# A change to a kernel

A Trainium2 kernel in Tile. Each change is traced through the code before it is run; then its result is given, and at the end why.

## The inputs

From the reference program:

~~~python
D_MODEL = 1024
BATCH = 1
SEQ = 256
DEPTH = 1
ATT_HEADS = 8
ATT_HEAD_DIM = 128
ATT_WIDTH = ATT_HEADS * ATT_HEAD_DIM
MOBA_BLOCK = 256
MOBA_TOPK = 3
Q_CHUNK = 128
ROPE_THETA = 500000.0
ROPE_DIM = ATT_HEAD_DIM // 4
GDN_HEADS = 8
GDN_KDIM = 128
GDN_VDIM = 128
GDN_KWIDTH = GDN_HEADS * GDN_KDIM
GDN_VWIDTH = GDN_HEADS * GDN_VDIM
CONV_WIDTH = 4
GDN_CHUNK = 64
EPS = 1e-6
NEG = -1e30
IN_SPLITS = [ATT_WIDTH, ATT_WIDTH, ATT_WIDTH, ATT_WIDTH,
             GDN_KWIDTH, GDN_KWIDTH, GDN_VWIDTH, GDN_VWIDTH,
             GDN_HEADS, GDN_HEADS,
             D_MODEL, D_MODEL]
IN_COLS = int(sum(IN_SPLITS))
IN_OFFSETS = [int(o) for o in np.cumsum(IN_SPLITS)[:-1]]
PLE_DIM = 256
MLA_HEADS = 8
MLA_NOPE_DIM = 64
MLA_ROPE_DIM = 32
MLA_V_DIM = 64
Q_LORA_RANK = 384
KV_LORA_RANK = 256
SB_HEADS = 8
SB_HEAD_DIM = 64
MLA_WIDTH = MLA_HEADS * MLA_V_DIM
SB_WIDTH = SB_HEADS * SB_HEAD_DIM
MIX_WIDTH = MLA_WIDTH + SB_WIDTH
ROPE_THETA_2 = 10000.0
Q_BLOCK = 128
def setup_inputs(seed=0):
    out = dict(first_inputs(seed))
    for name, value in second_inputs(seed + 1).items():
        if name != "x":
            out[name + "_2"] = value
    return out
def setup_inputs(seed=0):
    import zlib
    import numpy as np
    out = dict(_drawn_inputs(seed))
    spreads = {}
    factors = {'b_router_2': 2.797, 'b_gu_2': 8.0, 'b_dn_2': 8.0, 'g_ple_2': 22.497}
    for name, (base, spread) in spreads.items():
        noise = np.random.default_rng([zlib.crc32(name.encode()), seed]).standard_normal(out[name].shape)
        drawn = base * np.exp(spread * noise) if base else spread * noise
        out[name] = __import__('jax').numpy.asarray(drawn.astype(out[name].dtype))
    for name, factor in factors.items():
        out[name] = (out[name] * factor).astype(out[name].dtype)
    return out
~~~

## The kernel

This version passes the check below. Parts that the changes do not touch are left out, as marked.

~~~python
from contextlib import ExitStack
import concourse.bass as bass
import concourse.tile as tile
from concourse import mybir
from concourse._compat import with_exitstack
F32 = mybir.dt.float32
F32R = mybir.dt.float32r
I32 = mybir.dt.int32
U32 = mybir.dt.uint32
AF = mybir.ActivationFunctionType
ALU = mybir.AluOpType
AX = mybir.AxisListType
P = 128
S = 256
D = 1024
NEG = -1e30
EPS = 1e-6
LEVELS = (2, 4, 8, 16, 32, 64)
def _consts():
    import numpy as np
    r = np.arange(P)[:, None]
    c = np.arange(P)[None, :]
# ... lines 23 to 46 left out
    off, at = {}, 0
# ... lines 48 to 52 left out
_CARR, _COFF = _consts()
@with_exitstack
def tile_net(ctx: ExitStack, tc: tile.TileContext, a: dict, dbg=None):
    nc = tc.nc
    V, A, G, T, SY = nc.vector, nc.scalar, nc.gpsimd, nc.tensor, nc.sync
    dbg = dbg or {}
    cst = ctx.enter_context(tc.tile_pool(name="cst", bufs=1))
    st = ctx.enter_context(tc.tile_pool(name="st", bufs=1))
    sm = ctx.enter_context(tc.tile_pool(name="sm", bufs=4))
    hres = cst.tile([P, 2, D], F32, name="hres")
# ... lines 63 to 65 left out
    ctab = [cst.tile([P, cuts[i + 1] - cuts[i]], F32, name=f"C{i}") for i in range(2)]
    SY.dma_start(ctab[0], a["const"][:, :cuts[1]])
    def cc(k):
        o, n = _COFF[k]
        i = max(i for i in range(3) if cuts[i] <= o)
        return ctab[i][:, o - cuts[i]:o - cuts[i] + n]
    ident = cc("ident")
    RAW, HL = 3, 2
# ... lines 74 to 76 left out
    def load(src, kc, n, pool=None):
        if pool is None:
            i = count[0] % sum(n_ for _, n_ in raws)
            count[0] += 1
            pool, nb = raws[0] if i < raws[0][1] else raws[1]
        else:
            pool, nb = pool
        raw = pool.tile([P, 2048], F32, name="raw", bufs=nb)
        SY.dma_start(raw[:, :kc * n].rearrange("p (k n) -> p k n", k=kc), src.rearrange("(k p) n -> p k n", p=P))
        return raw
    def piece(src, kc, n, raw=None):
        if raw is None:
            raw = load(src, kc, n)
        i = count[1] % sum(n_ for _, n_ in parts)
        count[1] += 1
        pool, nb = parts[0] if i < parts[0][1] else parts[1]
        hi = pool.tile([P, 2048], F32R, name="whi", bufs=nb)
        lo = pool.tile([P, 2048], F32R, name="wlo", bufs=nb)
        m = kc * n
        split(hi[:, :m], lo[:, :m], raw[:, :m])
        v = lambda t: t[:, :m].rearrange("p (k n) -> p k n", k=kc)
        return v(hi), v(lo)
    def rows_piece(W, i, pool=None):
        nh, k0 = i // 2, (i % 2) * 4
        return load(W[k0 * P:(k0 + 4) * P, nh * 512:(nh + 1) * 512], 4, 512, pool)
    def proj_rows(pp, w, W, xh, xl, evac, raw=(), wide=2, name="pm"):
        pcs = []
        for i in range(4):
            r_ = raw[i] if i < len(raw) else rows_piece(W, i)
            if i < wide:
                hi, lo = r_ if isinstance(r_, tuple) else piece(None, 4, 512, r_)
                pcs.append([(hi[:, k], lo[:, k]) for k in range(4)])
            else:
                pcs.append([])
                for q in range(2):
                    h_ = w.tile([P, 2, 512], F32R, name="w4")
                    l_ = w.tile([P, 2, 512], F32R, name="w4")
                    split(h_, l_, r_[:, q * 1024:(q + 1) * 1024].rearrange("p (k n) -> p k n", k=2))
                    pcs[-1] += [(h_[:, k], l_[:, k]) for k in range(2)]
        for t in range(2):
            ts = slice(t * P, (t + 1) * P)
            for nh in range(2):
                ps = pp.tile([P, 512], F32, name=name)
                for k in range(8):
                    hi, lo = pcs[2 * nh + k // 4][k % 4]
                    T.matmul(ps, xh[:, k, ts], hi, start=k == 0, stop=False)
                    T.matmul(ps, xh[:, k, ts], lo, start=False, stop=False)
                    T.matmul(ps, xl[:, k, ts], hi, start=False, stop=k == 7)
                evac(t, nh, ps)
    def proj_tok_g(pp, w, xh, xl, nk, n, evac, raw=None):
        ps = [pp.tile([P, 512], F32, name="pm") for _ in range(2)]
# ... lines 128 to 142 left out
    def proj_tok_first(pp, w, xh, xl, n, evac, between, raw=(None, None)):
        step = 2048 // n
        pcs = [piece(w[k0 * P:min(k0 + step, 8) * P], min(step, 8 - k0), n, raw[k0 // step]) for k0 in (0, step)]
        for t in range(2):
            ts = slice(t * P, (t + 1) * P)
            ps = pp.tile([P, 512], F32, name="pm")
# ... lines 149 to 156 left out
    def proj_T_g(pp, w, xh, xl, nk, evac, raw=None):
        ps = [pp.tile([P, 512], F32, name="pm") for _ in range(2)]
# ... lines 159 to 174 left out
    def drain(g):
        for _ in g:
            pass
    def proj_tok(*x):
        drain(proj_tok_g(*x))
    def proj_T(*x):
        drain(proj_T_g(*x))
# ... lines 182 to 201 left out
    class Pool:
        def __init__(self, pool, **bufs):
            self.pool, self.bufs = pool, bufs
        def tile(self, shape, dt, name):
            return self.pool.tile(shape, dt, name=name, bufs=self.bufs[name])
    class Pair:
        def __init__(self, w):
            self.t = [w.tile([P, 4, S], F32R, name="w4") for _ in range(2)]
        def __getitem__(self, key):
            _, c, sl = key if len(key) == 3 else (*key, slice(None))
            return self.t[c // 4][:, c % 4, sl]
        def part(self, c0, n, sl=slice(None)):
            assert c0 // 4 == (c0 + n - 1) // 4
            return self.t[c0 // 4][:, c0 % 4:c0 % 4 + n, sl]
    class View:
        def __init__(self, pair, c0):
            self.p, self.c0 = pair, c0
        def __getitem__(self, key):
            return self.p[(key[0], key[1] + self.c0) + tuple(key[2:])]
    def rsqrt(ss, n, scale, eps, name):
        t = sm.tile([P, 16], F32, name="rs_t")
        r = sm.tile([P, 16], F32, name=name)
        V.tensor_scalar(t[:, :n], ss, scale, eps, ALU.mult, ALU.add)
        G.tensor_tensor(r[:, :n], t[:, :n], cc("nhalf")[:, :n], ALU.pow)
        return r
    def transpose(out, in_):
        k = in_.shape[0]
        T.transpose(out, in_, ident[:k, :k])
    def bc(ap, n):
        return ap[:, :, None].broadcast_to([ap.shape[0], ap.shape[1], n])
    def bm(ap, n):
        return ap[:, None, :].broadcast_to([ap.shape[0], n, ap.shape[1]])
    def split(hi, lo, src):
        A.copy(hi, src)
        V.tensor_sub(lo, src, hi.bitcast(F32))
    vT = cst.tile([P, 8 + P], F32, name="vT")
    voff = {"pre_norm_w": 0}
    v0 = cst.tile([8, P], F32, name="vrow0")
    SY.dma_start(v0, a["pre_norm_w"].rearrange("o (c p) -> (o c) p", p=P))
    SY.dma_start(hres[:, 1], xsrc[:, 1])
    def vec(n, i=0):
        return vT[:, voff[n] + i:voff[n] + i + 1]
    def vecs(n, i, k):
        return vT[:, voff[n] + i:voff[n] + i + k]
    def norm_T(wk, pm, x, gname, xh, xl, tiles=(0, 1)):
        for t in tiles:
            ss = sm.tile([P, 1], F32, name="n_ss")
            u = wk.tile([P, D], F32, name="w4")
# ... lines 250 to 252 left out
            for b in range(2):
                ps = pm.tile([P, 4, P], F32, name="pm")
                for j in range(4):
                    transpose(ps[:, j], u[:, (4 * b + j) * P:(4 * b + j + 1) * P])
                uT = wk.tile([P, 4, P], F32, name="w2")
# ... lines 258 to 260 left out
    def softmax_T(wk, pm, heads, qT, kT, scale, normalise, res):
        rsum = sm.tile([P, 2, 4], F32, name="sf_r")
        p1 = wk.tile([P, 4, 256], F32, name="w4")
        p0 = wk.tile([P, 4, 256], F32, name="w4")
        for t in range(2):
# ... lines 266 to 268 left out
            ssum = sm.tile([P, 4], F32, name="sf_s")
            mx = sm.tile([P, 4], F32, name="sf_m")
            for b in range(t + 1):
                ps = pm.tile([P, per, kn], F32, name="pm")
# ... lines 273 to 286 left out
        PT = []
        dst = [wk.tile([P, 4, P], F32, name="w2") for _ in range(3)]
        for i, (pr, k0) in enumerate(((p0, 0), (p1, 0), (p1, P))):
            ps = pm.tile([P, 4, P], F32, name="pm")
# ... lines 291 to 296 left out
    def rope(wk, dst, src, cos2, sin2, nh):
        t1 = wk.pool.tile([P, 8, 32], F32, name="rp1", bufs=2)[:, :nh]
        t2 = wk.pool.tile([P, 8, 32], F32, name="rp2", bufs=2)[:, :nh]
        V.tensor_tensor(t1, src, bm(cos2, nh), ALU.mult)
        V.tensor_tensor(t2[:, :, 0:16], src[:, :, 16:32], bm(sin2[:, 0:16], nh), ALU.mult)
        V.tensor_tensor(t2[:, :, 16:32], src[:, :, 0:16], bm(sin2[:, 16:32], nh), ALU.mult)
        V.tensor_tensor(dst, t1, t2, ALU.add)
    keep = Pool(ctx.enter_context(tc.tile_pool(name="keep", bufs=1)), w4=4)
    with ExitStack() as c1:
        wk = c1.enter_context(tc.tile_pool(name="wk", bufs=1))
        pp = c1.enter_context(tc.tile_pool(name="pp", bufs=4, space=bass.MemoryType.PSUM))
        pm = c1.enter_context(tc.tile_pool(name="ps", bufs=4, space=bass.MemoryType.PSUM))
        NB = {"w4": 18, "w2": 16, "w1": 4}
# ... lines 310 to 312 left out
        ps = pm.tile([P, P], F32, name="pm")
        transpose(ps[:, :8], v0)
        V.tensor_copy(vT[:, :8], ps[:, :8])
        xh = Pair(w)
        xl = Pair(w)
        norm_T(w, pm, x, "pre_norm_w", xh, xl)
        ctab.append(wk.tile([P, cuts[3] - cuts[2]], F32, name="C2"))
# ... lines 320 to 325 left out
        vr = wk.tile([P, P], F32, name="vrow1")
        at = 0
# ... lines 328 to 333 left out
        ps = pm.tile([P, P], F32, name="pm")
        transpose(ps[:, :at], vr[:at])
        V.tensor_copy(vT[:, 8:8 + at], ps[:, :at])
        gdnw = wk.tile([P, 1], F32, name="gdnw")
        V.tensor_scalar(gdnw, vec("gdn_norm_w"), 0.5, None, ALU.mult)
        cos2 = wk.tile([P, 2, 2, 16], F32, name="cos2")
        sin2 = wk.tile([P, 2, 2, 16], F32, name="sin2")
        c2f = cos2.rearrange("p t a b -> p t (a b)")
        s2f = sin2.rearrange("p t a b -> p t (a b)")
        def angles():
            posi = sm.tile([P, 2], I32, name="posi", bufs=1)
            SY.dma_start(posi, a["positions_2"].rearrange("o (t p) -> p (o t)", p=P))
            posf = sm.tile([P, 2], F32, name="posf", bufs=1)
            V.tensor_copy(posf, posi)
            ang = sm.tile([P, 2, 16], F32, name="ang", bufs=1)
            kk = sm.tile([P, 2, 16], F32, name="angk", bufs=1)
            V.tensor_tensor(ang, bc(posf, 16), bm(cc("inv2"), 2), ALU.mult)
            MAGIC = 12582912.0
            TWO_PI = 6.283185307179586
# ... lines 353 to 355 left out
            PI = 3.1415925
# ... lines 357 to 369 left out
        alog = wk.tile([P, 8], F32, name="alog")
        dtb = wk.tile([P, 8], F32, name="dtb")
        SY.dma_start(alog, a["a_log"].broadcast_to([P, 8]))
        SY.dma_start(dtb, a["dt_bias"].broadcast_to([P, 8]))
        bet = wk.tile([P, 2, 8], F32, name="bet")
        gg = wk.tile([P, 2, 8], F32, name="gg")
        expG = wk.tile([P, 2, 8], F32, name="expG")
        nexpG = wk.tile([P, 8], F32, name="nexpG")
        kdf = wk.tile([P, 8], F32, name="kdf")
        hbet = wk.tile([P, 2, 8], F32, name="hbet")
        def decays():
            hi, lo = piece(w_in[:, 8192:8208], 8, 16)
            ps = pp.tile([16, 256], F32, name="pm")
# ... lines 383 to 387 left out
            bt = w.tile([P, 256], F32, name="w1")
            A.copy(bt[:16], ps)
            yield 1.0
            ps = pm.tile([P, 2, 16], F32, name="pm")
# ... lines 392 to 397 left out
            ea = sm.tile([P, 8], F32, name="ea")
            A.activation(ea, alog, AF.Exp)
            sp = sm.tile([P, 2, 8], F32, name="sp")
# ... lines 401 to 406 left out
            ps = pm.tile([P, 4, 8], F32, name="pm")
# ... lines 408 to 410 left out
            Gc = sm.tile([P, 8], F32, name="Gc")
# ... lines 412 to 417 left out
        def conv_half(hh, res):
            for i in range(3):
                cv = w.tile([P, 4, S], F32, name="w4")
                def ev(b, ps, i=i, cv=cv):
                    xpad = wk.tile([P, 2, 260], F32, name="xpad", bufs=2)
# ... lines 423 to 432 left out
                    th = w.tile([P, 2, S], F32, name="w2")
# ... lines 434 to 442 left out
        def four(f):
            ps = pm.tile([P, 4, P], F32, name="pm")
            for j in range(4):
                f(j, ps[:, j])
            return ps
        def heads4(l, r):
            return four(lambda j, o: T.matmul(o, l(j), r(j), start=True, stop=True))
        def gdn_half(hh, cq, ck, cv):
            hs = slice(hh * 4, hh * 4 + 4)
            KQ = [w.tile([P, 4, 2, P], F32, name="w4") for _ in range(2)]
            KT = w.tile([P, 4, S], F32, name="w4")
            vb = w.tile([P, 2, 4, P], F32, name="w4")
            kdec = w.tile([P, 4, P], F32, name="w2")
            MT, QK, TT, Ts = [], [], [], []
            for t in range(2):
                ts = slice(t * P, (t + 1) * P)
                dm = w.tile([P, 4, P], F32, name="w2")
                gl = w.tile([P, 4, P], F32, name="w2")
# ... lines 461 to 467 left out
                for nm, src, sc in (("q", cq, P ** -0.5), ("k", ck, None)):
                    dst = tk[nm] = w.tile([P, 4, P], F32, name="w2")
                    ps = four(lambda j, o: transpose(o, src[:, j, ts]))
                    sq = w.tile([P, 4, P], F32, name="w2")
                    A.activation(sq, ps, AF.Square)
                    ss = sm.tile([P, 4], F32, name="l_ss")
# ... lines 474 to 479 left out
                kb = w.tile([P, 4, P], F32, name="w2")
# ... lines 481 to 490 left out
                mq = w.tile([P, 4, 2, P], F32, name="w4")
                for b in range(2):
                    ps = pm.tile([P, 2, 2, P], F32, name="pm")
# ... lines 494 to 499 left out
                tt = w.tile([P, 4, P], F32, name="w2")
# ... lines 501 to 504 left out
                tn = w.tile([P, 4, P], F32, name="w2")
# ... lines 506 to 509 left out
            for li, s in enumerate(LEVELS):
                ev = [Ts[t].rearrange("p h (b o s) -> p h b o s", o=2, s=s)[:, :, :, 0] for t in range(2)]
                ys, pss = [], []
                for t in range(2):
                    ps = pm.tile([P, 4, 64], F32, name="pm")
                    for j in range(4):
                        T.matmul(ps[:, j], MT[t][:, j], ev[t][:, j], start=True, stop=True)
                    y = w.tile([P, 4, 64], F32, name="w1")
# ... lines 518 to 520 left out
                if s == 64:
                    for t in range(2):
                        ps = pm.tile([P, 4, 64], F32, name="pm")
# ... lines 524 to 527 left out
                for t in range(2):
                    ps = pm.tile([P, 4, 64], F32, name="pm")
# ... lines 530 to 533 left out
                for t in range(2):
                    ps = four(lambda j, o: transpose(o, Ts[t][:, j]))
                    tt = w.tile([P, 4, P], F32, name="w2")
# ... lines 537 to 539 left out
            vn = [w.tile([P, 4, P], F32, name="w2") for _ in range(2)]
            st_ = w.tile([P, 4, P], F32, name="w2")
# ... lines 542 to 547 left out
            o = w.tile([P, 2, 4, P], F32, name="w4")
# ... lines 549 to 551 left out
            R = w.tile([P, 4, P], F32, name="w2")
# ... lines 553 to 564 left out
            oT = w.tile([P, 4, S], F32, name="w4")
            oTb[hh] = oT
            for t in range(2):
                sq = w.tile([P, 4, P], F32, name="w2")
                A.activation(sq, o[:, t], AF.Square)
                ss = sm.tile([P, 4], F32, name="l_ss")
# ... lines 571 to 578 left out
        def attn_proj(hh, tok):
            for i, nm in enumerate("qkv"):
                z = w.tile([P, 2, 4, P], F32, name="w4")
                def ev(t, ps, z=z, nm=nm):
                    p3 = ps.rearrange("p (h d) -> p h d", h=4)
                    A.copy(z[:, t], p3)
                    if nm != "v":
                        rope(w, z[:, t, :, 0:32], p3[:, :, 0:32], cc("cosa")[:, t * 32:t * 32 + 32],
                             cc("sina")[:, t * 32:t * 32 + 32], 4)
                base = i * 1024 + hh * 512
                yield from proj_tok_g(pp, w_in[:, base:base + 512], xh, xl, 8, 512, ev)
                tok[nm] = z
        def attn_half(hh, tok):
            qk = {}
            for nm in "qk":
                d = w.tile([P, 4, S], F32, name="w4")
# ... lines 595 to 601 left out
            PT, _ = res[0]
            oT = w.tile([P, 4, S], F32, name="w4")
# ... lines 604 to 608 left out
            ps = pm.tile([P, 4, P], F32, name="pm")
# ... lines 610 to 614 left out
        def z_half(base, hh, res):
            sz = w.tile([P, 4, S], F32, name="w4")
            def ev(b, ps):
                th = w.tile([P, 2, S], F32, name="w2")
                A.activation(th, ps, AF.Tanh, scale=0.5)
                V.scalar_tensor_tensor(sz[:, 2 * b:2 * b + 2], th, 1.0, ps, ALU.add, ALU.mult)
            yield from proj_T_g(pp, w_in[:, base + hh * 512:base + hh * 512 + 512], xh, xl, 8, ev)
            res.append(sz)
        def gate_half(br, hh, res):
            gt = w.tile([P, 4, S], F32, name="w4")
            def ev(b, ps):
                A.activation(gt[:, 2 * b:2 * b + 2], ps, AF.Tanh, scale=0.5)
            base = 8208 + br * 1024 + hh * 512
            yield from proj_T_g(pp, w_in[:, base:base + 512], xh, xl, 8, ev)
            res.append(gt)
        sza, szb, gates = [], [], []
# ... lines 631 to 652 left out
        mg = [w.tile([P, 4, S], F32, name="w4") for _ in range(2)]
        for br, (sz, wn) in enumerate(((sza, "w_branch_a"), (szb, "w_branch_b"))):
# ... lines 655 to 658 left out
            for hh in range(2):
                def ev(b, ps, br=br, hh=hh):
                    g = gates[br * 2 + hh][:, 2 * b:2 * b + 2]
                    m = mg[hh][:, 2 * b:2 * b + 2]
                    if br == 0:
                        V.scalar_tensor_tensor(m, g, 1.0, ps, ALU.add, ALU.mult)
                    else:
                        V.scalar_tensor_tensor(g, g, 1.0, ps, ALU.add, ALU.mult)
                        V.tensor_tensor(m, m, g, ALU.add)
# ... lines 668 to 674 left out
        pnw = w.tile([P, D], F32, name="w4")
        SY.dma_start(pnw, a["post_norm_w"].broadcast_to([P, D]))
        oo = [w.tile([P, D], F32, name="w4") for _ in range(2)]
        ssq = sm.tile([P, 2, 2], F32, name="po_ss")
        def ev(t, nh, ps):
            o = oo[t][:, nh * 512:nh * 512 + 512]
            A.copy(o, ps)
            j = w.tile([P, 512], F32, name="w2")
# ... lines 683 to 685 left out
            s1 = sm.tile([P, 1], F32, name="po_s1")
# ... lines 687 to 692 left out
        xh = Pair(keep)
        xl = Pair(keep)
# ... lines 695 to 699 left out
        cq = w.tile([P, 2, 384], F32, name="w4")
        ckv = w.tile([P, 2, 288], F32, name="w4")
        kr = sm.tile([P, 2, 1, 32], F32, name="kr", bufs=1)
        lh = Pair(w)
        ll = Pair(w)
        qtok = [w.tile([P, 8, 96], F32, name="w4") for _ in range(2)]
        ktok = [w.tile([P, 8, 96], F32, name="w4") for _ in range(2)]
        vm = w.tile([P, 2, 8, 64], F32, name="w4")
        om = w.tile([P, 2, 8, 64], F32, name="w4")
        osb = w.tile([P, 2, 8, 64], F32, name="w4")
        def latent(src, n, c0_, gname):
            for t in range(2):
# ... lines 712 to 715 left out
                sq = w.tile([P, 512], F32, name="w2")
                ss = sm.tile([P, 1], F32, name="n_ss")
# ... lines 718 to 722 left out
                ps = pm.tile([P, 4, P], F32, name="pm")
                for j in range(m):
                    transpose(ps[:, j], sq[:, j * P:(j + 1) * P])
                uT = w.tile([P, 4, P], F32, name="w2")
# ... lines 727 to 729 left out
        def lora(g):
            def ev(t, ps):
                p3 = ps.rearrange("p (h d) -> p h d", h=4)
                q3 = qtok[t][:, 4 * g:4 * g + 4]
                A.copy(q3[:, :, 0:64], p3[:, :, 0:64])
                rope(w, q3[:, :, 64:96], p3[:, :, 64:96], c2f[:, t], s2f[:, t], 4)
            yield from proj_tok_g(pp, a["w_uq_2"][0][:, g * 384:(g + 1) * 384], lh, ll, 3, 384, ev)
            def ev2(t, ps):
                p3 = ps.rearrange("p (h d) -> p h d", h=4)
                A.copy(ktok[t][:, 4 * g:4 * g + 4, 0:64], p3[:, :, 0:64])
                A.copy(vm[:, t, 4 * g:4 * g + 4], p3[:, :, 64:128])
            yield from proj_tok_g(pp, a["w_ukv_2"][0][:, g * 512:(g + 1) * 512], View(lh, 4), View(ll, 4), 2, 512, ev2)
        def mla(g):
            qT = w.tile([P, 4, S], F32, name="w4")
            kT = w.tile([P, 4, S], F32, name="w4")
            for src, dst in ((qtok, qT), (ktok, kT)):
                for t in range(2):
                    ps = pm.tile([P, 4, P], F32, name="pm")
# ... lines 748 to 754 left out
            for t in range(2):
                ps = pm.tile([P, 4, 64], F32, name="pm")
# ... lines 757 to 761 left out
        SC = 64 ** -0.5
        def stick(g, qsT, ksT, vs):
            sp0 = w.tile([P, 4, S], F32, name="w4")
            sp1 = w.tile([P, 4, P], F32, name="w2")
            ls0 = w.tile([P, 4, S], F32, name="w4")
            ls1 = w.tile([P, 4, P], F32, name="w2")
            parts = []
            for par in range(2):
                rs = slice(64 * par, 64 * par + 64)
                z0 = pm.tile([P, 2, S], F32, name="pm")
                z1 = pm.tile([P, 2, P], F32, name="pm")
# ... lines 773 to 776 left out
                for z, sp, ls in ((z0, sp0[:, hs], ls0[:, hs]), (z1, sp1[:, hs], ls1[:, hs])):
# ... lines 778 to 780 left out
                    zz = w.tile([P, 2, S], F32, name="w2")[:, :, :z.shape[2]]
# ... lines 782 to 792 left out
            for b in range(2):
                ps = pm.tile([P, 2, S], F32, name="pm")
# ... lines 795 to 799 left out
            ps = pm.tile([P, 4, P], F32, name="pm")
# ... lines 801 to 807 left out
            for t in range(2):
                ps = pm.tile([P, 4, 64], F32, name="pm")
# ... lines 810 to 818 left out
        def fill2():
# ... lines 820 to 824 left out
            qsT = w.tile([P, 4, S], F32, name="w4")
            ksT = w.tile([P, 4, S], F32, name="w4")
            vs = w.tile([P, 2, 512], F32, name="w4")
# ... lines 828 to 839 left out
        for t in range(2):
            ts = slice(t * P, (t + 1) * P)
            for src, c0_, gname in ((om, 0, "g_out_mla_2"), (osb, 4, "g_out_sb_2")):
                sf = src[:, t].rearrange("p h d -> p (h d)")
                sq = w.tile([P, 512], F32, name="w2")
                ss = sm.tile([P, 1], F32, name="n_ss")
# ... lines 846 to 848 left out
                ps = pm.tile([P, 4, P], F32, name="pm")
                for j in range(4):
                    transpose(ps[:, j], sq[:, j * P:(j + 1) * P])
                uT = w.tile([P, 4, P], F32, name="w2")
# ... lines 853 to 856 left out
    def plain(i, which, k):
        return which and i < 30 and i != DBL + 1 and (k == 2 or (i % 2 and k == 0))
    raw2 = ctx.enter_context(tc.tile_pool(name="raw2", bufs=1))
    raws.append((raw2, RAW2))
    parts.append((raw2, 1))
    NE = 32
    NJ = 15
    wgu = a["w_gu_2"].rearrange("o e d f -> (o e d) f")
    wdn = a["w_dn_2"].rearrange("o e d f -> (o e d) f")
    wo.append(rows_piece(a["w_o_2"][0], 3))
    def pieces(places):
        for i in range(len(places) + 1):
            if i < len(places):
                r = places[i]["row"]()
                for k in range(8):
                    yield wgu[bass.ds(r + k * P, P)], 1, 2 * D
            if i:
                r = places[i - 1]["row"]()
                for q in range(4):
                    yield wdn[bass.ds(r + q * 2 * P, 2 * P)], 2, D
    def ahead(order, n, pool=None):
        return [(load(src, kc, m, pool), kc, m) for src, kc, m in (next(order) for _ in range(n))]
    def in_register(ap):
        r = []
        def row():
            if not r:
                r.append(nc.values_load(ap, engines=[mybir.EngineType.SP], min_val=0, max_val=NE - 1) * D)
            return r[0]
        return row
    with ExitStack() as c3:
        kp = c3.enter_context(tc.tile_pool(name="kp", bufs=1))
        vm_ = kp.tile([P, 2, NE], F32, name="vm_")
        gate = kp.tile([P, 2, NE], F32, name="gate")
        sel = kp.tile([P, 2, NE], F32, name="sel")
        selp = kp.tile([P, 2, NE], F32, name="selp")
        ov = kp.tile([P, NE], F32, name="ov")
        st0 = kp.tile([P, NE], F32, name="st0")
        ce = kp.tile([P, NE], F32, name="ce")
        cnt = kp.tile([P, NE], F32, name="cnt")
        vo = kp.tile([P, 2], F32, name="vo")
        eidi = kp.tile([P, NE], I32, name="eidi")
        vp = kp.tile([P, 2, NE], F32, name="vp")
        gp = kp.tile([P, 2, NE], F32, name="gp")
        o0 = kp.tile([P, NE], F32, name="o0")
        novi = kp.tile([P, 1], I32, name="novi")
        bguT = kp.tile([P, NE, 16], F32, name="bguT")
        lgs = [kp.tile([P, NE], F32, name="lg", bufs=2) for _ in range(2)]
        m8 = [kp.tile([P, 8], F32, name="m8", bufs=2) for _ in range(2)]
# ... lines 905 to 907 left out
        DBL, NS = 16, 2
        def place(i):
            col = lambda x, y: lambda t: (x if i < NS else y)[:, t, i:i + 1]
            bias = lambda: bguT[:, i]
            v = [col(vm_, vp)] + [lambda t: vo[:, t:t + 1]] * (i == DBL)
            return dict(v=v, g=col(gate, gp), bias=lambda: bguT[:, i],
                        row=(lambda: i * D) if i < NS else in_register(eidi[0:1, i:i + 1]))
        with ExitStack() as c4:
            wk = c4.enter_context(tc.tile_pool(name="wk3", bufs=1))
            pm = c4.enter_context(tc.tile_pool(name="pm3", bufs=4, space=bass.MemoryType.PSUM))
            gmo = wk.tile([P, D], F32, name="gmo")
            SY.dma_start(gmo, a["g_moe_2"].broadcast_to([P, D]))
            brt = wk.tile([P, NE], F32, name="brt")
            SY.dma_start(brt, a["b_router_2"].broadcast_to([P, NE]))
            wr = wk.tile([P, 8, NE], F32, name="wr")
            SY.dma_start(wr, a["w_router_2"][0].rearrange("(k p) e -> p k e", p=P))
            sums = wk.tile([P, 2, P], F32, name="sums")
            SY.dma_start(sums, a["const"][:, cuts[2]:cuts[2] + 2 * P].rearrange("p (a b) -> p a b", a=2))
            ones, ustr = sums[:, 0], sums[:, 1]
            brs = [wk.tile([P, P], F32, name="br", bufs=4) for _ in range(4)]
# ... lines 928 to 933 left out
            us = [wk.tile([P, D], F32, name="u", bufs=2) for _ in range(2)]
            uTs = [wk.tile([P, 8, P], F32, name="uT", bufs=2) for _ in range(2)]
            ssq = sm.tile([P, 2, 2], F32, name="po_ss")
            def turn(t, b):
                hs = slice(b * 512, b * 512 + 512)
                V.tensor_tensor(us[t][:, hs], hres[:, t, hs], gmo[:, hs], ALU.mult)
                ps = pm.tile([P, 4, P], F32, name="pm")
# ... lines 941 to 943 left out
                sq = wk.tile([P, 512], F32, name="sq")
                A.activation(sq, hres[:, t, hs], AF.Square, accum_out=ssq[:, t, b:b + 1])
                if b:
                    s1 = sm.tile([P, 1], F32, name="po_s1")
                    V.tensor_tensor(s1, ssq[:, t, 0:1], ssq[:, t, 1:2], ALU.add)
                    rr.append(rsqrt(s1, 1, 1.0 / D, EPS, "n_r"))
            def choose(t):
                lg = lgs[t]
                ps = pm.tile([P, NE], F32, name="pm")
# ... lines 953 to 955 left out
                i8 = wk.tile([P, 8], U32, name="i8", bufs=2)
                f8 = wk.tile([P, 8], F32, name="f8", bufs=2)
# ... lines 958 to 963 left out
            for g in range(4):
                ps = pm.tile([P, P], F32, name="pm")
                transpose(ps, brs[g])
                A.copy(bguT[:, g * 8:(g + 1) * 8].rearrange("p e c -> p (e c)"), ps)
            with ExitStack() as c2b:
                pp = c2b.enter_context(tc.tile_pool(name="pp2b", bufs=4, space=bass.MemoryType.PSUM))
                def ev(t, nh, ps):
                    o = hres[:, t, nh * 512:nh * 512 + 512]
                    V.tensor_tensor(o, o, ps, ALU.add)
                    turn(t, nh)
                W = a["w_o_2"][0]
# ... lines 975 to 981 left out
            ps = pm.tile([P, 3, NE], F32, name="pm")
# ... lines 983 to 990 left out
            for t in range(2):
                uh.append(keep.tile([P, D], F32R, name="w4"))
                ul.append(keep.tile([P, D], F32R, name="w4"))
                A.activation(uh[t], us[t], AF.Copy, scale=rr[t][:, :1])
                V.scalar_tensor_tensor(ul[t], us[t], rr[t][:, :1], uh[t].bitcast(F32), ALU.mult, ALU.subtract)
        def gates():
            for t in range(2):
                nm = kp.tile([P, 1], F32, name="nm", bufs=2)
                lg = lgs[t]
                V.tensor_scalar(nm, m8[t][:, 0:1], -1.0, None, ALU.mult)
                A.activation(lg, lg, AF.Exp, bias=nm)
                V.tensor_tensor(lg, lg, sel[:, t], ALU.mult)
                sg = kp.tile([P, 1], F32, name="sg", bufs=2)
                V.tensor_reduce(sg, lg, AX.X, ALU.add)
                V.reciprocal(sg, sg)
                V.tensor_scalar(gate[:, t], lg, sg, None, ALU.mult)
            yield
        def changes():
            w1 = lambda nm: kp.tile([P, NE], F32, name=nm)
            most, mi, mf = kp.tile([P, 8], F32, name="most"), kp.tile([P, 8], U32, name="mi"), kp.tile([P, 1], F32, name="mf")
            x, n0 = w1("x"), w1("n0")
            V.tensor_copy(x, cnt)
            V.memset(x[:, :NS], -1.0)
            V.max(most, x)
            V.max_index(mi, most, x)
            V.tensor_copy(mf, mi[:, 0:1])
            V.tensor_scalar(o0, iota32, mf, None, ALU.is_equal)
            V.tensor_scalar(n0, o0, -1.0, 1.0, ALU.mult, ALU.add)
            V.tensor_scalar(x, iota32, -1.0, float(DBL), ALU.mult, ALU.add)
            V.tensor_tensor(x, x, o0, ALU.mult)
            V.tensor_tensor(x, x, iota32, ALU.add)
            V.tensor_copy(x[:, DBL:DBL + 1], mf)
            V.tensor_copy(eidi, x)
            yield
            for src, dst, own in ((vm_, vp, vo), (gate, gp, None)):
                x2 = kp.tile([P, 2, NE], F32, name="x2")
                V.tensor_tensor(x2, src, bm(o0, 2), ALU.mult)
                e = kp.tile([P, 2], F32, name="e", bufs=2)
                V.tensor_reduce(e, x2, AX.X, ALU.add)
                V.tensor_tensor(dst, src, bm(n0, 2), ALU.mult)
                for t in range(2):
                    V.scalar_tensor_tensor(dst[:, t], o0, src[:, t, DBL:DBL + 1], dst[:, t], ALU.mult, ALU.add)
                V.tensor_copy(dst[:, :, DBL], e)
                if own:
                    V.tensor_scalar(own, e, -64.0, None, ALU.add)
                yield
            x3 = wk.tile([P, NE, 16], F32, name="y", bufs=2)
            V.tensor_tensor(x3, bguT, bc(o0, 16), ALU.mult)
            e = kp.tile([P, 16], F32, name="e16")
            V.tensor_reduce(e, x3.rearrange("p e c -> p c e"), AX.X, ALU.add)
            V.tensor_tensor(x3, bc(o0, 16), bm(bguT[:, DBL], NE), ALU.mult)
            V.tensor_tensor(bguT, bguT, bc(n0, 16), ALU.mult)
            V.tensor_tensor(bguT, bguT, x3, ALU.add)
            V.tensor_copy(bguT[:, DBL], e)
            yield
        def overflow():
            V.tensor_scalar(ov, cnt, 64.0, None, ALU.is_gt)
            V.tensor_tensor(st0, ov, o0, ALU.mult)
            V.scalar_tensor_tensor(ov, cnt, 128.0, ov, ALU.is_gt, ALU.add)
            V.scalar_tensor_tensor(ov, cnt, 192.0, ov, ALU.is_gt, ALU.add)
            V.tensor_tensor(ov, ov, st0, ALU.subtract)
            cs = [ce, kp.tile([P, NE], F32, name="cs")]
            V.tensor_copy(cs[1], ov)
            for i in range(5):
                s_, d_ = cs[(i + 1) % 2], cs[i % 2]
                n = 1 << i
                V.tensor_copy(d_[:, :n], s_[:, :n])
                V.tensor_tensor(d_[:, n:], s_[:, n:], s_[:, :NE - n], ALU.add)
            yield
            V.tensor_copy(novi, ce[:, NE - 1:NE])
            V.tensor_tensor(st0, ce, ov, ALU.subtract)
            yield
        wk = c3.enter_context(tc.tile_pool(name="wk4", bufs=1))
        ph = c3.enter_context(tc.tile_pool(name="ph", bufs=4, space=bass.MemoryType.PSUM))
        pm = c3.enter_context(tc.tile_pool(name="pm4", bufs=4, space=bass.MemoryType.PSUM))
        def gather(bs):
            vs = [v for b in bs for v in b["v"]]
            nb = len(vs)
            dd = wk.tile([P, 2, 2, 64], F32R, name="dd", bufs=1)
# ... lines 1070 to 1072 left out
            xs = wk.tile([P, 8, 2, 2, 64], F32R, name="xs", bufs=2)
            for i, b in enumerate(bs):
                b["xs"] = xs[:, :, i] if len(b["v"]) == 1 else xs.rearrange("p c a b s -> p c a (b s)")
            for b in range(4):
                ps = pm.tile([P, 2, 2, 2, 64], F32, name="pm")
# ... lines 1078 to 1088 left out
        def scatter_rows(b):
            dg = wk.tile([P, 2, 2, 64], F32, name="dg", bufs=1)
# ... lines 1091 to 1095 left out
            ps = pm.tile([P, 2, P], F32, name="pm")
            for t in range(2):
                transpose(ps[:, t], dg[:, t].rearrange("p a s -> p (a s)"))
            dgT = wk.tile([P, 2, P], F32, name="dgT", bufs=5)
# ... lines 1100 to 1102 left out
        def activation(b):
            n = len(b["v"])
            m = 8 // n
            for z in range(n):
                gl = []
                for i in range(2):
                    ps = pm.tile([P, m, 64 * n], F32, name="pm")
                    for c_ in range(m):
                        h = b["hs"][i][:, (z * m + c_) * P:(z * m + c_ + 1) * P]
                        if n == 1:
                            T.matmul(ps[:, c_], h, cc("fold"), start=True, stop=True)
                        else:
                            transpose(ps[:, c_], h)
                    g = wk.tile([P, m, 64 * n], F32, name="sw", bufs=3)
                    V.tensor_tensor(g, ps, bc(b["bias"]()[:, i * 8 + z * m:i * 8 + z * m + m], 64 * n), ALU.add)
                    if i:
                        V.tensor_scalar(g, g, 7.0, -7.0, ALU.min, ALU.max)
                    else:
                        V.tensor_scalar(g, g, 7.0, None, ALU.min)
                        A.activation(g, g, AF.Silu, scale=1.702)
                    gl.append(g)
                    yield
                g, l = gl
                V.scalar_tensor_tensor(g, l, 1.0, g, ALU.add, ALU.mult)
                act = wk.tile([P, m, 2, 64 * n], F32R, name="act", bufs=2)
                A.activation(act[:, :, 0], g, AF.Copy, scale=1 / 1.702)
                V.scalar_tensor_tensor(act[:, :, 1], g, 1 / 1.702, act[:, :, 0].bitcast(F32), ALU.mult, ALU.subtract)
                b["act"].append(act)
                yield
        def combine(bs):
            ys, dgs = [b["y"] for b in bs], [b["dg"] for b in bs]
            for t in range(2):
                for nh in range(2):
                    ns = slice(nh * 512, nh * 512 + 512)
                    ps = pm.tile([P, 512], F32, name="pm")
                    for i, (y, dg) in enumerate(zip(ys, dgs)):
                        T.matmul(ps, dg[:, t], y[:, ns], start=i == 0, stop=i == len(ys) - 1)
                    o = hres[:, t, ns]
                    V.tensor_tensor(o, o, ps, ALU.add)
                    yield
        def bias_of(ev):
            br = wk.tile([P, 512], F32, name="sw", bufs=3)[:16, :P]
            SY.dma_start(br, a["b_gu_2"][0].rearrange("e (c p) -> e c p", p=P)[bass.ds(ev, 1)].rearrange("o c p -> (o c) p"))
            ps = pm.tile([P, 16], F32, name="pm")
            transpose(ps, br)
            bi = wk.tile([P, 16], F32, name="bie")
            V.tensor_copy(bi, ps)
            return bi
        def run(places, order, ready, more=None):
# ... lines 1152 to 1158 left out
            def nxt(plain):
                if not ready:
                    ready.extend(ahead(order, 1))
                raw, kc, n = ready.pop(0)
                if plain:
                    return [raw[:, :kc * n].rearrange("p (k n) -> p k n", k=kc)]
                return piece(None, kc, n, raw)
            def parts_of(x):
                if x.shape[-1] == 64:
                    return [(x.rearrange("p l s -> p (l s)"), 2)]
                return [(x[:, 0], 2), (x[:, 1], 1)]
            def product(out, xs, ws, k, ns, first, last):
                if len(ws) == 1:
                    ps = [(x.bitcast(F32), ws[0]) for x, _ in xs]
                else:
                    ps = [(x, w_) for x, n_ in xs for w_ in ws[:n_]]
                for j, (x, w_) in enumerate(ps):
                    T.matmul(out, x, w_[:, k, ns], start=first and not j, stop=last and j == len(ps) - 1)
            chores = []
            def chore():
                while chores:
                    try:
                        next(chores[0])
                        return
                    except StopIteration:
                        chores.pop(0)
            def flush():
                while chores:
                    chore()
            rows = gather(pairs[0])
            if more:
                chores.extend(more[-1])
            chores.append(scatter_rows(places[0]))
            done = []
            for i in range(n + 1):
                if i < n:
                    b = places[i]
                    if not i:
                        next(rows)
                    hp = [ph.tile([P, 512], F32, name="ph") for _ in range(4)]
                    for k in range(8):
                        if not i and k in (2, 4, 6):
                            next(rows)
                        ws = nxt(plain(i, 0, k))
                        x = parts_of(b["xs"][:, k])
                        for q in range(4):
                            product(hp[q], x, ws, 0, slice(q * 512, q * 512 + 512), k == 0, k == 7)
                        chore()
                    flush()
                    b["act"] = []
                    b["hs"] = [wk.tile([P, D], F32, name="hs", bufs=2) for _ in range(2)]
# ... lines 1210 to 1212 left out
                if i:
                    b = places[i - 1]
                    if i == n:
                        while len(b["act"]) < len(b["v"]):
                            chore()
                    yp = [pm.tile([P, 512], F32, name="pm") for _ in range(2)]
                    for q in range(4):
                        ws = nxt(plain(i, 1, q))
                        for k in range(2):
# ... lines 1222 to 1224 left out
                            for n_ in range(2):
                                product(yp[n_], aw, ws, k, slice(n_ * 512, n_ * 512 + 512), q + k == 0, q == 3 and k == 1)
                        for _ in range(1 + (i == n)):
                            chore()
                    b["y"] = wk.tile([P, D], F32, name="y", bufs=2)
# ... lines 1230 to 1232 left out
                if i + 1 < n:
                    chores.append(scatter_rows(places[i + 1]))
                if len(done) == 2 or done and i >= n - 1:
                    chores.append(combine(done))
                    done = []
                chores.extend(gather(p) for p in pairs if i + 2 < n and p[0] is places[i + 2])
                if more and i in more:
                    chores.append(more[i]())
            flush()
        def biases():
            bdn = wk.tile([P, D], F32, name="y", bufs=2)
            SY.dma_start(bdn[:NE], a["b_dn_2"][0])
            gT = wk.tile([P, 2, P], F32, name="dgT", bufs=5)
            ps = pm.tile([P, 2, P], F32, name="pm")
# ... lines 1247 to 1249 left out
            for t in range(2):
                for nh in range(2):
                    ns = slice(nh * 512, nh * 512 + 512)
                    ps = pm.tile([P, 512], F32, name="pm")
                    T.matmul(ps, gT[:NE, t], bdn[:NE, ns], start=True, stop=True)
                    V.tensor_tensor(hres[:, t, ns], hres[:, t, ns], ps, ALU.add)
                    yield
        def further():
# ... lines 1258 to 1261 left out
            with tc.If(nov > 0):
                with tc.For_i(0, nov) as jv:
                    ji = wk.tile([P, 2], I32, name="ji")
                    cur = wk.tile([P, 2, 2], F32, name="cur")
                    oh = wk.tile([P, NE], F32, name="oh")
                    x1 = wk.tile([P, NE], F32, name="x1")
                    bs = wk.tile([P, 2], F32, name="bs")
                    jf = wk.tile([P, 1], F32, name="jf")
# ... lines 1270 to 1288 left out
                    one = [dict(row=lambda: ej * D, v=[lambda t: cur[:, 0, t:t + 1]], g=lambda t: cur[:, 1, t:t + 1],
                                bias=lambda: bi)]
                    run(one, pieces(one), [])
            raws[:], parts[:] = both
            count[:] = [0, 2]
        big = raw2, RAW2
        pv = []
        def embed():
            w_ = load(a["w_ple_proj_2"][0], 2, D)
            pt = wk.tile([P, 2, 256], F32, name="sw", bufs=3)
            SY.dma_start(pt, a["p_2"][0, 0].rearrange("(t p) d -> p t d", p=P))
            ps = pm.tile([P, 2, 2, P], F32, name="pm")
# ... lines 1301 to 1303 left out
            pT = wk.tile([P, 2, S], F32, name="sw", bufs=3)
            V.tensor_copy(pT, ps.rearrange("p k t q -> p k (t q)"))
            yield
            hi, lo = piece(None, 2, D, w_)
            qh, ql = piece(None, 2, S, pT.rearrange("p k s -> p (k s)"))
            pv.append(wk.tile([P, 2, D], F32, name="xs", bufs=2))
            for t in range(2):
                ts = slice(t * P, (t + 1) * P)
                for nh in range(2):
                    ns = slice(nh * 512, nh * 512 + 512)
                    ps = pm.tile([P, 512], F32, name="pm")
                    for k in range(2):
                        T.matmul(ps, qh[:, k, ts], hi[:, k, ns], start=k == 0, stop=False)
                        T.matmul(ps, qh[:, k, ts], lo[:, k, ns], start=False, stop=False)
                        T.matmul(ps, ql[:, k, ts], hi[:, k, ns], start=False, stop=k == 1)
                    A.copy(pv[0][:, t, ns], ps)
                    if nh:
                        yield
        run(places, order, ready, {-1: [gates(), changes(), overflow()], 2: biases, NE - 2: embed})
# ... lines 1323 to 1325 left out
        count[1] = 0
        gate_w = [rows_piece(a["w_ple_gate_2"][0], i, big) for i in range(4)]
        gate_w[:2] = [piece(None, 4, 512, w_) for w_ in gate_w[:2]]
        further()
        gf = wk.tile([P, D], F32, name="act", bufs=2)
        SY.dma_start(gf, a["g_final_2"][None, :].broadcast_to([P, D]))
        xh = Pair(keep)
        xl = Pair(keep)
        ssq = sm.tile([P, 2, 2], F32, name="po_ss")
        rr = []
        def total(t):
            s1 = sm.tile([P, 1], F32, name="po_s1")
            V.tensor_tensor(s1, ssq[:, t, 0:1], ssq[:, t, 1:2], ALU.add)
            return rsqrt(s1, 1, 1.0 / D, EPS, "n_r")
        for t in range(2):
            ts = slice(t * P, (t + 1) * P)
            for b in range(2):
                ps = pm.tile([P, 4, P], F32, name="pm")
                for j in range(4):
                    transpose(ps[:, j], hres[:, t, (4 * b + j) * P:(4 * b + j + 1) * P])
                uT = wk.tile([P, 4, P], F32, name="sw", bufs=3)
                V.tensor_tensor(uT, ps, bc(vecs("g_ple_2", 4 * b, 4), P), ALU.mult)
                split(xh.part(4 * b, 4, ts), xl.part(4 * b, 4, ts), uT)
            for b in range(2):
                sg = wk.tile([P, 512], F32, name="sw", bufs=3)
                A.activation(sg, hres[:, t, b * 512:b * 512 + 512], AF.Square, accum_out=ssq[:, t, b:b + 1])
            rr.append(total(t))
        ssq = sm.tile([P, 2, 2], F32, name="po_ss")
        def ev(t, nh, ps):
            ns = slice(nh * 512, nh * 512 + 512)
            o = hres[:, t, ns]
            sg = wk.tile([P, 512], F32, name="sw", bufs=3)
            A.activation(sg, ps, AF.Sigmoid, scale=rr[t][:, :1])
            V.tensor_tensor(sg, sg, pv[0][:, t, ns], ALU.mult)
            V.tensor_tensor(o, o, sg, ALU.add)
            A.activation(sg, o, AF.Square, accum_out=ssq[:, t, nh:nh + 1])
            if nh == 0:
                return
            r = total(t)
# ... lines 1365 to 1368 left out
        class Rest:
            names = ["hs", "hs", "y", "y"]
            def tile(self, shape, dt, name):
                return wk.tile(shape, dt, name=self.names.pop(), bufs=2)
        proj_rows(ph, Rest(), a["w_ple_gate_2"][0], xh, xl, ev, gate_w, 3, "ph")
_INS = ["x", "pre_norm_w", "w_in", "conv_w", "a_log", "dt_bias", "gdn_norm_w", "w_branch_a", "w_branch_b", "w_out",
        "post_norm_w", "p_2", "positions_2", "w_in_2", "g_attn_2", "g_cq_2", "w_uq_2", "g_ckv_2", "w_ukv_2",
        "g_out_mla_2", "g_out_sb_2", "w_o_2", "g_moe_2", "w_router_2", "b_router_2", "w_gu_2", "b_gu_2", "w_dn_2",
        "b_dn_2", "g_ple_2", "w_ple_gate_2", "w_ple_proj_2", "g_final_2"]
def kernel(**inputs):
    import numpy as np
    import concourse.bacc as bacc
    from concourse.bass_utils import run_bass_kernel_spmd
    nc = bacc.Bacc("TRN2", target_bir_lowering=False, num_devices=1)
    arrays, aps = {}, {}
    for name in _INS + ["const"]:
        v = np.ascontiguousarray(_CARR if name == "const" else inputs[name])
        arrays[f"in_{name}_dram"] = v
        aps[name] = nc.dram_tensor(f"in_{name}_dram", v.shape, mybir.dt.from_np(v.dtype), kind="ExternalInput").ap()
    aps["out"] = nc.dram_tensor("out_0_dram", (1, S, D), F32, kind="ExternalOutput").ap()
# ... lines 1389 to 1393 left out
~~~

## The check

Each version is built for the chip and then run in the instruction-level simulator with its race detector on. The run must end, and the outputs must be finite and agree with the reference within bounds. A version can fail by a data race, a semaphore race, a deadlock, NaN or inf, wrong values, a read of memory that it has not written, or a refusal by the build. The simulator fills memory that was never written with NaN and refuses most reads of bytes that still belong to an earlier tile. Tile gives a tile its slot at its first write; tiles of one tag take their slots in the order in which the code first writes them, while other ready work may be reordered; a deadlock over slots is found when the kernel is built. The race detector takes semaphore waits and drains, with what follows from them, as order. Queue order serves between TensorE's matmuls and transposes, except in the row-tile case below; on another engine it does not order a compute instruction's write after an earlier compute instruction's read, whatever the distance. It also counts as data races, when nothing orders them, two engines on one PSUM bank and 32-partition quadrant, reads included; two matmuls from different row tiles of one tiling mode into one bank and quadrant; and two Pool instructions in which different Q7 cores both read or both write the same 16 partitions, the cores being counted from each operand's start partition. A wait on an engine's compute instruction covers its earlier compute instructions. Most reads of SBUF or PSUM bytes last written under another tensor's name are refused, padding included.

## Change 1, to the kernel above

~~~diff
--- before.py
+++ after.py
@@ -1303,23 +1303,16 @@
                     transpose(ps[:, k, t], pt[:, t, k * P:(k + 1) * P])
             pT = wk.tile([P, 2, S], F32, name="sw", bufs=3)
             V.tensor_copy(pT, ps.rearrange("p k t q -> p k (t q)"))
+            w_ = w_[:, :2 * D].rearrange("p (k n) -> p k n", k=2)
             yield
-            hi, lo = piece(None, 2, D, w_)
-            qh, ql = piece(None, 2, S, pT.rearrange("p k s -> p (k s)"))
-            pv.append(wk.tile([P, 2, D], F32, name="xs", bufs=2))
-            for t in range(2):
-                ts = slice(t * P, (t + 1) * P)
+            for t in range(2):
                 for nh in range(2):
-                    ns = slice(nh * 512, nh * 512 + 512)
-                    ps = pm.tile([P, 512], F32, name="pm")
+                    ps = ph.tile([P, 512], F32, name="ph")
+                    pv.append(ps)
                     for k in range(2):
-                        T.matmul(ps, qh[:, k, ts], hi[:, k, ns], start=k == 0, stop=False)
-                        T.matmul(ps, qh[:, k, ts], lo[:, k, ns], start=False, stop=False)
-                        T.matmul(ps, ql[:, k, ts], hi[:, k, ns], start=False, stop=k == 1)
-                    A.copy(pv[0][:, t, ns], ps)
-                    if nh:
-                        yield
-        run(places, order, ready, {-1: [gates(), changes(), overflow()], 2: biases, NE - 2: embed})
+                        T.matmul(ps, pT[:, k, t * P:(t + 1) * P], w_[:, k, nh * 512:nh * 512 + 512], start=k == 0, stop=k == 1)
+                    yield
+        run(places, order, ready, {-1: [gates(), changes(), overflow()], 2: biases, NE - 1: embed})
         if "h3" in dbg:
             SY.dma_start(dbg["h3"].rearrange("(t p) d -> p t d", p=P), hres)
             return
@@ -1356,7 +1349,7 @@
             o = hres[:, t, ns]
             sg = wk.tile([P, 512], F32, name="sw", bufs=3)
             A.activation(sg, ps, AF.Sigmoid, scale=rr[t][:, :1])
-            V.tensor_tensor(sg, sg, pv[0][:, t, ns], ALU.mult)
+            V.tensor_tensor(sg, sg, pv[2 * t + nh], ALU.mult)
             V.tensor_tensor(o, o, sg, ALU.add)
             A.activation(sg, o, AF.Square, accum_out=ssq[:, t, nh:nh + 1])
             if nh == 0:
@@ -1370,7 +1363,7 @@
             names = ["hs", "hs", "y", "y"]
             def tile(self, shape, dt, name):
                 return wk.tile(shape, dt, name=self.names.pop(), bufs=2)
-        proj_rows(ph, Rest(), a["w_ple_gate_2"][0], xh, xl, ev, gate_w, 3, "ph")
+        proj_rows(pm, Rest(), a["w_ple_gate_2"][0], xh, xl, ev, gate_w, 3, "pm")
 _INS = ["x", "pre_norm_w", "w_in", "conv_w", "a_log", "dt_bias", "gdn_norm_w", "w_branch_a", "w_branch_b", "w_out",
         "post_norm_w", "p_2", "positions_2", "w_in_2", "g_attn_2", "g_cq_2", "w_uq_2", "g_ckv_2", "w_ukv_2",
         "g_out_mla_2", "g_out_sb_2", "w_o_2", "g_moe_2", "w_router_2", "b_router_2", "w_gu_2", "b_gu_2", "w_dn_2",
~~~

### Trace

1. The diff, hunk by hunk.
 - In `embed`, `w_` becomes a `[P, 2, D]` view of the raw F32 tile. The two `piece` calls disappear, and with them two uses of the `whi`/`wlo` tags.
 - The `[P, 2, D]` SBUF tile under tag `xs` (bufs=2) and the four `A.copy` evacuations are removed. Four `ph.tile([P, 512], F32, name="ph")` tiles are appended to `pv` instead, each 2048 bytes per partition, which is one PSUM bank.
 - Twelve split matmuls per token tile become four plain F32 ones. There is now a `yield` after each of the four tiles.
 - The key for `embed` in `more` moves from `NE - 2` to `NE - 1`.
 - In the last `ev`, the second operand becomes `pv[2 * t + nh]`, a PSUM operand.
 - The final `proj_rows` takes `pm` with tag `"pm"` in place of `ph` with tag `"ph"`.

2. Shapes of the new matmuls. `pT` is `[P, 2, S]`, so `pT[:, k, t * P:(t + 1) * P]` is a `[128, 128]` stationary operand. `w_[:, k, nh * 512:nh * 512 + 512]` is a `[128, 512]` moving operand. The output is 512 fp32 columns, exactly one bank. `load` returned a `[P, 2048]` tile, and 2 * D = 2048, so the view covers the bytes that the DMA of `load(a["w_ple_proj_2"][0], 2, D)` wrote, with the same k/n order. Both operands are F32. Each group has `start=k == 0` and `stop=k == 1` over k = 0, 1, in a bank of its own, so no other group's first matmul clears its bits. Shapes and flags hold.

3. Could F32 operands lose precision against the former hi/lo form? The former code formed hi*hi + hi*lo + lo*hi from the F32R split. The plain kernel path already multiplies F32 by F32, for instance `T.matmul(ps, gT[:NE, t], bdn[:NE, ns], ...)` in `biases`. Nothing is cast down here, so wrong values are not indicated.

4. Index of `pv`. The appends occur for (t, nh) = (0,0), (0,1), (1,0), (1,1), giving indices 0, 1, 2, 3. The reader uses `2 * t + nh`, giving the same numbers. `proj_rows` calls `evac(t, nh, ps)` in that order as well. The correspondence is right.

5. Legality of the new read. `V.tensor_tensor(sg, sg, pv[2 * t + nh], ALU.mult)` has one SBUF input and one PSUM input. The Trainium skill's PSUM page allows VectorE at most one tensor input from PSUM, and there is exactly one. The output `sg` is SBUF. This operand is allowed.

6. PSUM capacity. Pool `ph` has bufs=4 and pool `pm4` has bufs=4, each tile at most one bank: 4 + 4 = 8 banks, the whole partition. No pool was enlarged, so the total is unchanged. It also follows that no ninth bank exists for anything else.

7. Does `embed` get its `ph` slots during the main `run`? Here `places` should hold NE = 32 entries, since the former key `NE - 2` and the test `i < 30` in `plain` fit 32. At trip i = 0, `hp` takes four `ph` tiles. They are presumably read into `hs` in left-out lines, since `b["hs"]` is allocated directly after the flush. A middle trip such as i = 15 takes four again, each slot waiting for the copies of trip 14. At i = 31, `hp` takes the last four, and then `chores.append(more[i]())` queues `embed`. Trip i = 32 has no `hp`, because `if i < n` is false. So `embed`'s four tiles take the four slots once trip 31's `hp` has been evacuated. The move to `NE - 1` keeps `embed` from competing with trip 31. Within the main run there is no cycle.

8. Does `w_` hold a raw slot too long? Its readers are the four matmuls of `embed`, which depend on `pT` and on those four free slots. Both are satisfied inside trip 32 or by the final `flush()`. Later raw loads wait at most for those matmuls. The cycle question for `raw` closes there.

9. How long do the four `pv` tiles live? Their last accessor is the `V.tensor_tensor` in the last `ev`, called from `proj_rows` at the end. In the former version the PSUM tile was read by `A.copy(pv[0][:, t, ns], ps)` at once and its slot was free. Only one of the two `xs` slots stayed held. Now all four `ph` slots stay held from `embed` to the final `ev`.

10. What asks for `ph` between those points? After the main `run` come `gate_w`, then `further()`, and only then `ev`. Inside `further`, under `with tc.If(nov > 0):` and `with tc.For_i(0, nov) as jv:`, stands `run(one, pieces(one), [])`. With one place, n = 1. Trip i = 0 satisfies `if i < n` and executes `hp = [ph.tile([P, 512], F32, name="ph") for _ in range(4)]`. These are first written by `product(hp[q], ...)` at k = 0, for q = 0 to 3. `run` reads the same `ph` as `embed`: the only printed binding in `c3` is the pool with bufs=4. Lines 1258 to 1261 and 1270 to 1288 of `further` are left out, but the `hp` line and the call are printed.

11. Following slots by hand. On arrival at `further`, slots 0 to 3 of tag `ph` belong to `pv[0]` to `pv[3]`. The first matmul into `hp[0]` needs one of them released. The release of `pv[0]` depends on all its accessors, the last being the multiply in `ev` for t = 0, nh = 0. That multiply reads an `sg` produced from `proj_rows`' matmuls, whose `xh`/`xl` come from `hres`.

12. Could the scheduler run that `ev` ahead of `further` to break the cycle? The loop's `combine` writes `hres` with `V.tensor_tensor(o, o, ps, ALU.add)`, and the later `transpose(ps[:, j], hres[:, t, ...])` reads it. So `xh`, the gate product and `ev` all depend on the loop. The loop in turn needs a `ph` slot that only `ev` releases. This is a closed cycle of slot waits.

13. Would `nov == 0` at run time avoid it? The body is traced and given slots at build time whether or not the branch is taken, so the input values do not matter.

14. The last hunk: `proj_rows(pm, ..., "pm")` takes four `pm` tiles in turn, after the transposes' `pm` tiles, and each is read in `ev` when its product ends. The `pv` banks lie in `ph`, so a TensorE write to `pm` and a VectorE read of `pv` fall in different banks. Moving the projection to `pm` relieves the final phase, but `further` stands before it and still uses `ph`.

15. Weighing. Operands, values, indices and bank separation hold. The one fault found is certain on every schedule: four persistent `pv` tiles fill all four `ph` slots, while the overflow loop between their write and their read requests four more. The build should find a deadlock over slots before any simulation.

Verdict before the run: it deadlocks (chance of passing: 4 in 100).

### Result

The version deadlocked.

~~~text
DeadlockException: Deadlock detected!
Tile ph_14104 (needed by I-14035, BassTileConditionalBlock from kernel.py::1262) is waiting for a slot of tag 'ph' (without tag= or offset=, a tile's tag is its name) of pool 'ph' (bufs=4); all of that tag's slots are held by ph_13964, ph_13981, ph_13984, ph_13990.
If the tiles on a line above must be live at the same time, raise bufs= for their tag or give some of them another tag.
  line 1382, in kernel: with tile.TileContext(nc) as tc:
~~~

## Trying a fix

Steps 9 to 12 found it: `ph_13964`, `ph_13981`, `ph_13984` and `ph_13990` are the four `pv` tiles, and `ph_14104` is a tile of `hp` inside the conditional block, I-14035. A repair must write `pv` after `further()`; eight banks leave no spare four.

~~~diff
--- before.py
+++ after.py
@@ -1313,5 +1313,5 @@
                         T.matmul(ps, pT[:, k, t * P:(t + 1) * P], w_[:, k, nh * 512:nh * 512 + 512], start=k == 0, stop=k == 1)
                     yield
-        run(places, order, ready, {-1: [gates(), changes(), overflow()], 2: biases, NE - 1: embed})
+        run(places, order, ready, {-1: [gates(), changes(), overflow()], 2: biases})
         if "h3" in dbg:
             SY.dma_start(dbg["h3"].rearrange("(t p) d -> p t d", p=P), hres)
@@ -1321,4 +1321,5 @@
         gate_w[:2] = [piece(None, 4, 512, w_) for w_ in gate_w[:2]]
         further()
+        drain(embed())
         gf = wk.tile([P, D], F32, name="act", bufs=2)
         SY.dma_start(gf, a["g_final_2"][None, :].broadcast_to([P, D]))
~~~

After `further()` no code asks for `ph` except `embed`, so its four tiles may stay until the last `ev`, while `proj_rows` turns over `pm`. The plain F32 products and PSUM reads remain. `load` now runs after `count[:] = [0, 2]`, so it draws on `raws[0]`, not on `big`, which `gate_w` occupies. The remaining risk is the left-out start of `further`, which likely narrows `raws` and `parts`; one load fewer before it should do no harm. Chance of passing: 88 in 100.

The patched version passed the check.

The patch cures the fault for the check; the patched version was not run on a chip. It gives up `embed`'s place at `NE - 1` among the chores of `run`, and its `load` before `further()`. "A repair must write `pv` after `further()`" is too strong: emptying the products into SBUF before `further()`, as the kernel above does from `pm`, also leaves `ph` free. That `raws` and `parts` narrow was a guess at left-out lines. That only `embed` asks for `ph` after `further()` rests on the printed lines; lines 1365 to 1368 of the kernel above, in the last `ev`, are left out.

## Why change 1 failed

The rule comes from the check's text on slots and from the message: a slot is free again only after the last use of its tile, so a late reader that depends on work needing that slot closes a cycle. Before the change, `embed` used `pm` tiles emptied by `A.copy` into an `xs` tile, and it held no `ph` slot across `further`.

On a chip. The build stops while the instructions are being ordered, so no program exists and nothing reaches a chip.

The trace in hindsight. The trace's verdict was right, and steps 9 to 12 decide it. Step 13's point that the body gets slots whether or not the branch runs fits a stop at the conditional block. Step 8's count is wrong: it speaks of the four matmuls of `embed`, but two token tiles, two column halves and two values of k make eight. Its conclusion does not depend on that number.

Step 7 assumed 32 places and the `hs` copies from left-out lines, and said so. Its claim that the main `run` has no cycle with `embed` at `NE - 1` is not tested by the patched version, which calls `embed` after `further()`.

The patched version keeps the plain F32 products of step 3, the PSUM operand of step 5 and the projection in `pm` of step 14. They passed together.

To carry over. When a change keeps tiles alive from an early producer to a late reader, count the tag's slots against every request for that tag in between, including those inside a conditional block, and check whether the late reader depends on the work that makes the request.
